# A change to a kernel

A Trainium2 kernel in Tile for eight cores. Each change is traced through the code before it is run; then its result is given, and at the end why.

## The inputs

From the reference program:

~~~python
D_MODEL = 1024
BATCH = 1
SEQ = 512
DEPTH = 2
GRID_W = 64
CTX_LEN = 256
EPS = 1e-6
N_MOD = 6
POOL_GROUPS = 4
POOL_GDIM = D_MODEL // 16
POOL_DIM = POOL_GROUPS * POOL_GDIM
POOL_WINDOWS = (2, 4, 8, 16)
SSD_HEADS = 4
SSD_HEAD_DIM = 64
SSD_INNER = SSD_HEADS * SSD_HEAD_DIM
SSD_GROUPS = 2
SSD_STATE = 64
SSD_CONV = 5
SSD_CHUNK = 128
SSD_DIRS = 2
SSD_XBC = SSD_INNER + 2 * SSD_GROUPS * SSD_STATE
SSD_PROJ = SSD_INNER + SSD_XBC + SSD_DIRS * SSD_HEADS
ATTN_HEADS = 4
ATTN_KV_HEADS = 2
HEAD_DIM = 128
ATTN_REP = ATTN_HEADS // ATTN_KV_HEADS
ATTN_DIM = ATTN_HEADS * HEAD_DIM
KV_DIM = ATTN_KV_HEADS * HEAD_DIM
ATTN_PROJ = ATTN_DIM + 2 * KV_DIM
Q_BLOCK = 128
ROPE_THETA = 10000.0
D_MIX = POOL_DIM + SSD_INNER + ATTN_DIM
D_IN = POOL_DIM + SSD_PROJ + ATTN_PROJ
D_FF = -(-(8 * D_MODEL) // (3 * 256)) * 256
kernel_name = 'hybrid_pool_ssd_gqa_dit_block'
_drawn_inputs = setup_float32
def setup_float32(seed: int = 0) -> dict:
    key = jax.random.key(0)
    ks = jax.random.split(key, 24)
    f32 = jnp.float32
    def nrm(k, shape, scale):
        return jax.random.normal(k, shape, f32) * scale
    dt0 = jnp.exp(jax.random.uniform(ks[13], (DEPTH, SSD_DIRS, SSD_HEADS), f32, math.log(1e-3), math.log(1e-1)))
    return {
        'x': nrm(ks[0], (BATCH, SEQ, D_MODEL), 1.0),
        'c': nrm(ks[1], (BATCH, D_MODEL), 1.0),
        'ctx': nrm(ks[2], (BATCH, CTX_LEN, D_MODEL), 1.0),
        'c_ctx': nrm(ks[3], (D_MODEL,), 1.0),
        'norm1_w': 1.0 + nrm(ks[4], (DEPTH, D_MODEL), 0.05),
        'norm2_w': 1.0 + nrm(ks[5], (DEPTH, D_MODEL), 0.05),
        'w_mod': nrm(ks[6], (DEPTH, D_MODEL, N_MOD * D_MODEL), 0.5 * D_MODEL ** -0.5),
        'b_mod': nrm(ks[7], (DEPTH, N_MOD * D_MODEL), 0.02),
        'w_in': nrm(ks[8], (DEPTH, D_MODEL, D_IN), D_MODEL ** -0.5),
        'pool_w': nrm(ks[9], (DEPTH, POOL_GROUPS, POOL_GDIM, POOL_GDIM), POOL_GDIM ** -0.5),
        'pool_scale': 1.0 + nrm(ks[10], (DEPTH, POOL_DIM), 0.1),
        'conv_w': nrm(ks[11], (DEPTH, SSD_CONV, SSD_XBC), SSD_CONV ** -0.5),
        'conv_b': nrm(ks[12], (DEPTH, SSD_XBC), 0.02),
        'dt_bias': dt0 + jnp.log(-jnp.expm1(-dt0)),
        'a_log': jnp.log(jax.random.uniform(ks[14], (DEPTH, SSD_DIRS, SSD_HEADS), f32, 1.0, 16.0)),
        'd_skip': 1.0 + nrm(ks[15], (DEPTH, SSD_DIRS, SSD_HEADS), 0.1),
        'ssd_norm_w': 1.0 + nrm(ks[16], (DEPTH, SSD_INNER), 0.05),
        'q_norm_w': 1.0 + nrm(ks[17], (DEPTH, HEAD_DIM), 0.05),
        'k_norm_w': 1.0 + nrm(ks[18], (DEPTH, HEAD_DIM), 0.05),
        'w_out': nrm(ks[19], (DEPTH, D_MIX, D_MODEL), D_MIX ** -0.5),
        'w1': nrm(ks[20], (DEPTH, D_MODEL, D_FF), D_MODEL ** -0.5),
        'w3': nrm(ks[21], (DEPTH, D_MODEL, D_FF), D_MODEL ** -0.5),
        'w2': nrm(ks[22], (DEPTH, D_FF, D_MODEL), D_FF ** -0.5),
    }
def setup_float32(seed=0):
    import zlib
    import numpy as np
    out = dict(_drawn_inputs(seed))
    spreads = {}
    factors = {'ctx': 4.852,
     'norm1_w': 3.055,
     'pool_scale': 2.761,
     'conv_b': 8.0,
     'd_skip': 8.0,
     'ssd_norm_w': 5.096,
     'q_norm_w': 8.0,
     'k_norm_w': 8.0}
    for name, (base, spread) in spreads.items():
        noise = np.random.default_rng([zlib.crc32(name.encode()), seed]).standard_normal(out[name].shape)
        drawn = base * np.exp(spread * noise) if base else spread * noise
        out[name] = jnp.asarray(drawn.astype(out[name].dtype))
    for name, factor in factors.items():
        out[name] = (out[name] * factor).astype(out[name].dtype)
    return out
def setup_inputs():
    return {k: jnp.asarray(v).astype(jnp.bfloat16) for k, v in setup_float32(0).items()}
~~~

## The kernel

This version passes the check below. Parts that the changes do not touch are left out, as marked.

~~~python
import numpy as np
import ml_dtypes
import concourse.bass as bass
from concourse import mybir
BF = mybir.dt.bfloat16
F32 = mybir.dt.float32
AF = mybir.ActivationFunctionType
OP = mybir.AluOpType
AX = mybir.AxisListType
GRP = [list(range(8))]
EPS = 1e-6
NEG = -1.0e30
TB_TRI, TB_SELC, TB_POOL = 0, 128, 256
TB_N = 256 + 480
TF_COS, TF_SIN, TF_TRI, TF_SEL, TF_OHB = 0, 128, 256, 384, 480
TF_N = 488
def input_shard_spec():
    ax = ("core_a", "core_b", "hbm")
    return {
        "x": (None, ax, None),
        "ctx": (None, ax, None),
        "c": (None, ax),
        "c_ctx": (ax,),
        "w_mod": (None, ax, None),
        "w1": (None, None, ax),
        "w3": (None, None, ax),
        "w2": (None, ax, None),
    }
def _slot_tokens():
    toks = []
    for half in range(2):
        toks += [("x", half * 32 + j) for j in range(32)]
        toks += [("c", half * 16 + j) for j in range(16)]
    return toks
# ... lines 35 to 92 left out
def xv(ap):
    return ap.rearrange("... (h t) -> ... h t", h=2)
def kernel(tc, ins, outs):
    nc = tc.nc
    pe, dve, act, gp, sp = nc.tensor, nc.vector, nc.scalar, nc.gpsimd, nc.sync
# ... lines 98 to 103 left out
    with contextlib.ExitStack() as es:
# ... lines 105 to 109 left out
        def psS(shape, dt=F32, tag="s", bufs=4):
            return ps.tile(shape, dt, name=tag, tag=tag, bufs=bufs)
        def psB(shape, dt=F32):
            return ps.tile(shape, dt, name="b", tag="b", bufs=2)
        def nosync(b, *aa):
            for a in aa:
                tc.add_manual_dep(b.ins, a.ins.name, mybir.DependencyInfo(
                    mybir.DependencyClass.NoSync, mybir.DependencyReason.DATA), reason="order")
        def gate(d, a):
            if a is not None:
                tc.add_manual_dep(d.ins, a.ins.name, mybir.DependencyInfo(
                    mybir.DependencyClass.Sync, mybir.DependencyReason.DATA), reason="gate")
        ET = mybir.EngineType
        es.enter_context(tc.manual_schedule(engines={ET.PE, ET.DVE, ET.Activation, ET.Pool}))
        chain, depth, hold = [], [4], [None]
        def stream(**kw):
            d = sp.dma_start(**kw)
            gate(d, hold[0])
            if len(chain) >= depth[0]:
                gate(d, chain[-depth[0]])
            chain.append(d)
            return d
        cc_ = cpool.tile([128, 2], BF, name="cc_")
        wmod = {0: wp.tile([128, 6144], BF, name="wmod0", tag="wmod")}
        xin = cpool.tile([96, 1024], BF, name="xin")
        ident = cpool.tile([128, 128], BF, name="ident")
        ones = cpool.tile([128, 128], BF, name="ones")
        onesd = cpool.tile([128, 128], BF, name="onesd")
        onesf = cpool.tile([128, 128], F32, name="onesf")
# ... lines 139 to 141 left out
        vst = cpool.tile([128, 2, 128], BF, name="vst")
# ... lines 143 to 156 left out
        def load_win(l, nm):
            for p in wpieces(l, nm):
                p()
        def wpieces(l, nm):
            dct, c0, c1 = {"wxb": (wxb, 512, 1032), "wkv": (wkv, 1544, 2056), "wq": (wq, 1032, 1544), "wpz": (wpz, 0, 512)}[nm]
            dct[l] = wp.tile([128, 8, c1 - c0], BF, name=nm, tag=nm)
            return [lambda j=j: stream(out=dct[l][:, j * 2:(j + 1) * 2],
                                       in_=ins["w_in"][l, j * 256:(j + 1) * 256, c0:c1].rearrange("(k p) n -> p k n", p=128))
                    for j in range(4)]
        hs_r, g_r = pid // 2, pid // 4
        pidv = nc.vector.partition_id()
        tf = cpool.tile([128, TF_N], F32, name="tf")
        qkw = cpool.tile([96, 2, 2, 128], BF, name="qkw")
        cwst = cpool.tile([6, 2, 256], BF, name="cwst")
        tb = cpool.tile([128, TB_N], BF, name="tb")
        hv = cpool.tile([128, 3, 16], BF, name="hv")
# ... lines 173 to 193 left out
        psc = cpool.tile([4, 2, 128], BF, name="psc")
        pwst = cpool.tile([64, 2, 4, 64], BF, name="pwst")
        def load_rest(g):
            hold[0] = g
            for c in tail:
                c()
            hold[0] = None
            sp.dma_start(out=psc[:, :, 0:64], in_=ins["pool_scale"][:, :].rearrange("l (j r) -> j l r", r=64))
            sp.dma_start(out=psc[:, :, 64:128], in_=ins["ssd_norm_w"][:, :].rearrange("l (j r) -> j l r", r=64))
            sp.dma_start(out=pwst[:], in_=ins["pool_w"][:, :, :, :].rearrange("l g c d -> c l g d"))
        wo, w13, w2 = {}, {}, {}
        def load_wo(l, part=7):
            if l not in wo:
                wo[l] = wp.tile([128, 8, 1024], BF, name="wo", tag="wo")
            W = ins["w_out"][l]
            if part & 1:
                stream(out=wo[l][0:64, 0:4], in_=W[0:256].rearrange("(j r) n -> r j n", r=64))
                stream(out=wo[l][64:128, 0:4], in_=W[256:512].rearrange("(j r) n -> r j n", r=64))
            if part & 2:
                stream(out=wo[l][:, 4:6], in_=W[512:768].rearrange("(j r) n -> r j n", r=128))
            if part & 4:
                stream(out=wo[l][:, 6:8], in_=W[768:1024].rearrange("(j r) n -> r j n", r=128))
        def load_w13(l, q, part=3):
            if l not in w13:
                w13[l] = wp.tile([128, 8, 2, 352], BF, name="w13", tag="w13")
            for j, n in enumerate(("w1", "w3")):
                if part >> j & 1:
                    stream(out=w13[l][:, 4 * q:4 * q + 4, j],
                           in_=ins[n][l, 512 * q:512 * q + 512].rearrange("(k p) n -> p k n", p=128))
        def load_w2(l):
            w2[l] = wp.tile([128, 3, 1024], BF, name="w2", tag="w2")
            stream(out=w2[l][:, 0:2], in_=ins["w2"][l, 0:256].rearrange("(j r) n -> r j n", r=128))
            stream(out=w2[l][0:96, 2], in_=ins["w2"][l, 256:352])
        def load_wmod(l, c0, c1):
            if l not in wmod:
                wmod[l] = wp.tile([128, 6144], BF, name="wmod1", tag="wmod")
            for c in range(c0, c1, 2048):
                stream(out=wmod[l][:, c:c + 2048], in_=ins["w_mod"][l][:, c:c + 2048])
        sc32 = cpool.tile([128, 2], F32, name="sc32")
        act.activation(sc32[:], cc_[:], AF.Silu)
        act.preload_act_table_set("natural_log_exp_and_others")
        sc4 = cpool.tile([128, 2, 2], BF, name="sc4")
        dve.tensor_copy(sc4[:, 0], sc32[:])
        dve.tensor_tensor(sc4[:, 1], sc32[:], sc4[:, 0], OP.subtract)
        modp = {}
        mod = {l: cpool.tile([128, 48, 2], F32, name=f"mod{l}") for l in range(2)}
        bcol = {}
        def vec_cols(l, p=None):
            if p is None:
                p = psS([128, 64], BF)[:]
                pe.transpose(p, vst[0:64, l], ident[0:64, 0:64])
            t = cpool.tile([128, 64], F32, name=f"bcol{l}")
            dve.tensor_copy(t[:], p)
            bcol[l] = t
        def mod_mm(l, t0, t1, nm, al=None, split=False):
# ... lines 249 to 253 left out
            snd0 = tp.tile([128, n, 2], F32, name="mods0")
            snd = cpool.tile([128, n, 2], F32, name=f"mods{nm}")
            modp[l, t0] = snd
            def fin():
                dve.tensor_copy(snd0[:], p[:, :, 0:2])
                dve.tensor_tensor(snd[:], snd0[:], p[:, :, 2:4], OP.add)
# ... lines 260 to 262 left out
        def mod_ex(l, t0, t1):
            n = t1 - t0
            snd = modp[l, t0]
            rcv = cpool.tile([128, 8, n * 2], F32, name="modr", tag="modr")
            with tc.collective(replica_groups=GRP, shared_outs=[rcv[:]], sems=1) as cc:
                cc.remote_dma_broadcast_einops(rcv[:], snd[:].rearrange("p a b -> p (a b)"), remote_sem=cc.sems[0],
                                               repeat="R p f -> S p R f")
                cc.wait_inc(cc.sems[0], 16, acquire=[rcv[:]])
            modp[l, t0] = rcv
        def mod_red(l, t0, t1):
            n = t1 - t0
            red = tp.tile([128, n * 2], F32, name="modred")
            dve.tensor_reduce(red[:], modp[l, t0][:].rearrange("p r f -> p f r"), axis=AX.X, op=OP.add)
            dve.tensor_tensor(mod[l][:, t0:t1], red[:].rearrange("p (a b) -> p a b", b=2),
                              bcol[l][:, t0:t1].unsqueeze(2).to_broadcast([128, n, 2]), OP.add)
        AS = {}
        def mod_as(l, which):
            sc = mod[l][:, (1 + 3 * which) * 8:(2 + 3 * which) * 8]
            A = cpool.tile([128, 8, 2], F32, name=f"A{l}{which}")
            nw = bcol[l][:, 48 + 8 * which:56 + 8 * which].unsqueeze(2).to_broadcast([128, 8, 2])
            t = tp.tile([128, 8, 2], F32, name="mtmp")
            dve.tensor_scalar(t[:], sc, 1.0, None, OP.add)
            dve.tensor_tensor(A[:], t[:], nw, OP.mult)
            AS[l, which] = (A, mod[l][:, 24 * which:24 * which + 8])
        epsc = cpool.tile([128, 1], F32, name="epsc")
        dve.memset(epsc[:], EPS)
        xsT = ap_.tile([128, 8, 96], F32, name="xsT")
        mod_mm(0, 0, 16, "0a")
        mod_ex(0, 0, 16)
        sq0 = ap_.tile([128, 8, 96], BF, name="sq0", tag="u0")
# ... lines 293 to 299 left out
        def rstd(out, in_, scale, nm):
            np_, sh = in_.shape[0], list(in_.shape)
            t = tp.tile([128] + sh[1:], F32, name=nm, bufs=1)
            act.activation(t[0:np_], in_, AF.Ln, scale=scale, bias=epsc[0:np_])
            act.activation(out, t[0:np_], AF.Exp, scale=-0.5)
        wrm = cpool.tile([128, 512], BF, name="wrm")
        gp.memset(wrm[:], 1.0)
        def warm(n):
            pw_ = psS([128, 512])
            for _ in range(n):
                pe.matmul(pw_[:], ident[:], wrm[:], start=True, stop=True)
        def warm_b(n):
            pw_ = psB([128, 512])
            for _ in range(n):
                pe.matmul(pw_[:], ident[:], wrm[:], start=True, stop=True)
        def stats(src, n, nsplit=1, sq=None):
            if sq is None:
                sq = tp.tile([128, 8, 96], BF, name="sq")
                m = 8 // nsplit
                for q in range(nsplit):
                    act.activation(sq[:, q * m:(q + 1) * m, 0:n], src[:, q * m:(q + 1) * m], AF.Square)
            pss = psS([128, 96])
            for k in range(8):
                pe.matmul(pss[:, 0:n], onesd[:], sq[:, k, 0:n], start=(k == 0), stop=(k == 7))
            rs = tp.tile([128, 96], F32, name="rs")
            rstd(rs[:, 0:n], pss[:, 0:n], 1.0, "rsl")
            return rs
# ... lines 327 to 341 left out
        def pre_k(src, T, T1, h, kk, A):
            ks = slice(4 * kk, 4 * kk + 4)
            H = T // 2
            for ci, a0, a1 in [(0, 0, 32)] + ([(1, 32, 48)] if H == 48 else []):
                if h is None:
                    v = lambda a: a[:, ks, 0:T].rearrange("p k (h t) -> p k h t", h=2)[:, :, :, a0:a1]
                    dve.tensor_tensor(v(T1), v(src), A[:, ks, ci].unsqueeze(2).unsqueeze(3).to_broadcast([128, 4, 2, a1 - a0]), OP.mult)
                else:
                    v = lambda a: a[:, ks, h * H + a0:h * H + a1]
                    dve.tensor_tensor(v(T1), v(src), A[:, ks, ci].unsqueeze(2).to_broadcast([128, 4, a1 - a0]), OP.mult)
        def fin_k(T1, H, h, kk, rs, S, dst):
            ks = slice(4 * kk, 4 * kk + 4)
            t1 = T1[:, ks, h * H:(h + 1) * H]
            dve.tensor_tensor(t1, t1, rs.unsqueeze(1).to_broadcast([128, 4, H]), OP.mult)
            for ci, a0, a1 in [(0, 0, 32)] + ([(1, 32, 48)] if H == 48 else []):
                dve.tensor_tensor(dst[:, ks, a0:a1], t1[:, :, a0:a1], S[:, ks, ci].unsqueeze(2).to_broadcast([128, 4, a1 - a0]), OP.add)
        def new_t1():
            return tp.tile([128, 8, 96], F32, name="t1", bufs=1)
        C6, S6, cw, cbias, hsel, scol, ncA, pscl = {}, {}, {}, {}, {}, {}, {}, {}
        def layer_consts(l):
            c2 = cpool.tile([96, 2, 128], F32, name="c2", tag="c2")
            s2 = cpool.tile([96, 2, 128], F32, name="s2", tag="s2")
            cos = tf[0:96, TF_COS:TF_COS + 128]
            sin = tf[0:96, TF_SIN:TF_SIN + 128].rearrange("p (a f t) -> p a f t", a=2, f=2)
            for j in range(2):
                w = qkw[:, j, l]
                gp.tensor_tensor(c2[:, j], cos, w, OP.mult)
                for hf in range(2):
                    w_ = w.rearrange("p (a f t) -> p a f t", a=2, f=2)[:, :, 1 - hf]
                    gp.tensor_tensor(s2[:, j].rearrange("p (a f t) -> p a f t", a=2, f=2)[:, :, hf], sin[:, :, hf], w_, OP.mult)
            C6[l], S6[l] = c2, s2
        def conv_consts(l):
# ... lines 374 to 376 left out
            cwc = cpool.tile([128, 16], F32, name=f"cwc{l}")
            cwb = cpool.tile([128, 2], BF, name=f"cwb{l}")
            cbs = cpool.tile([128, 2], F32, name=f"cbs{l}")
# ... lines 380 to 383 left out
            def pe_part():
                pcb = psS([128, 1])
                pe.matmul(pcb[:], tb[:, TB_SELC:TB_SELC + 128], cwb[:, 0:1], start=True, stop=True)
                return pcb
            def dve_part(pcb):
                cwm = cpool.tile([128, 2, 5, 128], BF, name="cwm", tag="cwm")
                for k in range(5):
                    (gp if l else dve).tensor_scalar(cwm[:, 0, k], ident[:], cwc[:, k:k + 1], None, OP.mult)
                for k in range(5):
                    (gp if l else dve).tensor_scalar(cwm[:, 1, k], tb[:, TB_SELC:TB_SELC + 128], cwc[:, 8 + k:9 + k], None, OP.mult)
                cw[l], cbias[l] = cwm, cbs
                hm = tp.tile([128, 3, 8], F32, name="hm")
                dve.tensor_tensor(hm[:], hv[:, :, l * 8:(l + 1) * 8],
                                  tf[:, TF_OHB:TF_OHB + 8].unsqueeze(1).to_broadcast([128, 3, 8]), OP.mult)
                h3 = cpool.tile([128, 3], F32, name=f"h3{l}")
# ... lines 399 to 401 left out
            def act_part():
                ea = cpool.tile([128, 1], F32, name=f"ea{l}")
                act.activation(ea[:], hsel[l][:, 1:2], AF.Exp)
                ncA[l] = ea
            return pe_part, dve_part, act_part
        def fold_consts():
            p = psS([128, 80], BF)
            for l in range(2):
                pe.transpose(p[:, 4 * l:4 * l + 4], psc[0:4, l], ident[0:4, 0:4])
            pe.transpose(p[:, 16:80], vst[0:64, 1], ident[0:64, 0:64])
            sc_ = cpool.tile([128, 8], F32, name="scol")
            dve.tensor_copy(sc_[:], p[:, 0:8])
            psl = cpool.tile([64, 8], F32, name="psl")
            dve.tensor_copy(psl[:], p[0:64, 0:8])
            for l in range(2):
                scol[l] = sc_[:, 4 * l:4 * l + 4]
                pscl[l] = psl[:, 4 * l:4 * l + 4]
            vec_cols(1, p[:, 16:80])
        xpad = ap_.tile([128, 2, 776], BF, name="xpad")
        gp.memset(xpad[:], 0.0)
        P_all = ap_.tile([128, 3, 8, 96], BF, name="P_all")
        gp.memset(P_all[:, 2], 0.0)
        nones = cpool.tile([128, 128], BF, name="nones")
        p3 = cpool.tile([128, 6, 128], BF, name="p3")
        gp.memset(p3[:], 0.0)
        gp.memset(nones[:], -1.0)
        Pst = ap_.tile([128, 6, 64], F32, name="Pst")
        gp.memset(Pst[:], 0.0)
        ysrc = ap_.tile([64, 8, 96], BF, name="ysrc")
        gp.memset(ysrc[:], 0.0)
        def table(name):
            act.preload_act_table_set(name)
        dirv = pidv % 2
        FW, BW = (4, 5, 0, 1, 2, 3), (5, 4, 3, 2, 1, 0)
        def blk(k):
            c = BW[k] - FW[k]
            return dirv * c + FW[k] if c > 0 else FW[k] - dirv * (-c)
        HL = (True, False)
# ... lines 440 to 442 left out
        hi = ap_.tile([128, 8, 96], BF, name="hi")
        lo = ap_.tile([128, 8, 96], BF, name="lo")
# ... lines 445 to 448 left out
        for l in range(2):
            last = l == 1
            A, S = AS[l, 0]
# ... lines 452 to 463 left out
            dts = ap_.tile([96, 8], F32, name="dts")
            W = wxb[l]
            if l == 0:
                xBs = ap_.tile([128, 8, 96], BF, name="xBs")
                Cs = ap_.tile([128, 96], BF, name="Cs")
# ... lines 469 to 499 left out
            xBr = ap_.tile([128, 8, 96], BF, name="xBr")
            Cr = ap_.tile([128, 8, 96], BF, name="Cr")
            dtr = ap_.tile([96, 8, 8], F32, name="dtr")
            with tc.collective(replica_groups=GRP, shared_outs=[xBr[:], Cr[:], dtr[:]], sems=3) as cc:
                s0, s1, s2 = cc.sems
                cc.remote_dma_broadcast_einops(xBr[:], xBs[:], remote_sem=s0, rearrange="R p S f -> S p R f")
                cc.remote_dma_broadcast_einops(Cr[:], Cs[:], remote_sem=s1, repeat="R p f -> S p R f")
                cc.remote_dma_broadcast_einops(dtr[:], dts[:], remote_sem=s2, repeat="R p f -> S p R f")
                cc.wait_inc(s2, 16, acquire=[dtr[:]])
                cc.wait_inc(s0, 16, acquire=[xBr[:]])
                cc.wait_inc(s1, 16, acquire=[Cr[:]])
            if l == 0:
                layer_consts(0)
            hls = (hi, lo) if HL[l] else (hi,)
            nh = len(hls)
            def proj(o, p, w, c0, c1, ks=range(8)):
                for k in ks:
                    pe.matmul(o, p[:, k], w[:, k, c0:c1], start=(k == 0 and p is hi), stop=(k == 7 and p is hls[-1]))
            sm = lambda nm, dt=F32, n=6: tp.tile([128, n], dt, name=nm, bufs=1)
# ... lines 519 to 525 left out
            pk = psS([96, 256])
            for p in hls:
                proj(pk[:], p, wkv[l], 0, 256)
            for j, src in enumerate((xBr, Cr)):
                v = src[:].rearrange("p r (h t) -> p (r h) t", h=2)
                gp.tensor_copy(xpad[:, j, 2:514].rearrange("p (a t) -> p a t", t=32), v[:, :, 0:32])
                gp.tensor_copy(xpad[:, j, 518:774].rearrange("p (a t) -> p a t", t=16), v[:, :, 32:48])
            ssk = tp.tile([96, 6], F32, name="ssk", bufs=1)
            sqk = tp.tile([96, 4, 128], F32, name="sqk", tag="t1", bufs=1)
            kcp = tp.tile([96, 2, 128], F32, name="kcp", bufs=1)
            qcp = tp.tile([96, 4, 128], F32, name="qcp", bufs=1)
            rk = tp.tile([96, 6], F32, name="rk", bufs=1)
            qkh = tp.tile([96, 6, 128], BF, name="qkh", bufs=1)
            qkl = tp.tile([96, 6, 128], BF, name="qkl", bufs=1)
            v5 = lambda a: a.rearrange("p h (a f t) -> p h a f t", a=2, f=2)
            def rope(eng, h0, n, src):
                j = 1 if h0 else 0
                r1 = tp.tile([96, n, 128], F32, name=f"r1{j}", tag=f"r{j}")
                r2 = tp.tile([96, n, 128], F32, name=f"r2{j}", tag=f"r{j}")
# ... lines 545 to 576 left out
            next(rq)
            rkk = rope(gp, 4, 2, kcp[:])
            next(rkk)
            next(rkk)
# ... lines 581 to 583 left out
            tms = ap_.tile([96, 8, 160], BF, name="tms")
            act.copy(tms[:, :, 0:128].rearrange("p (v r) c -> p v r c", v=2),
                     pv_[:].rearrange("p (v c) -> p v c", v=2).unsqueeze(2).to_broadcast([96, 2, 4, 128]))
            dto = tp.tile([96, 8, 8], F32, name="dto", bufs=1)
            dtt = tp.tile([96, 8], F32, name="dtt", bufs=1)
# ... lines 589 to 598 left out
            next(rq)
            vdt, ab, ex, ln, dt_, a_ = sm("vdt"), sm("abd"), sm("exd"), sm("lnd"), sm("dtd"), sm("ad")
            dve.tensor_scalar(vdt[:], pdt[:], hsel[l][:, 0:1], None, OP.add)
            dve.scalar_tensor_tensor(ab[:], vdt[:], -1.0, vdt[:], OP.mult, OP.max)
            act.activation(ex[:], ab[:], AF.Exp, scale=-1.0)
            act.activation(ln[:], ex[:], AF.Ln, bias=1.0)
            next(rq)
            dve.scalar_tensor_tensor(dt_[:], vdt[:], 0.0, ln[:], OP.max, OP.add)
            dve.tensor_scalar(a_[:], dt_[:], ncA[l][:, 0:1], -1.0, OP.mult, OP.mult)
            next(rkk)
            next(rkk)
            def conv(j, pc, part):
                c0, o, n = ((0, 0, 512), (512, 516, 256))[part]
                for k in range(5):
                    pe.matmul(pc[:, c0:c0 + n], cw[l][:, j, k], xpad[:, j, o + k:o + k + n], start=(k == 0), stop=(k == 4))
# ... lines 614 to 616 left out
            atq = ap_.tile([128, 8, 48 * nh], BF, name="atq", tag="u1")
            atk = [ap_.tile([128, 8, 96], BF, name=f"atk{j}") for j in range(nh)]
            def tr_q(j):
                pTq = psS([128, 4, 96], BF)
                for h in range(4):
                    pe.transpose(pTq[:, h], (qkh, qkl)[j][:, h], ident[0:96, 0:96])
                return lambda cp: cp(atq[:, :, 48 * j:48 * j + 48], pTq[:].rearrange("p h (f t) -> p (h f) t", f=2))
            def tr_k(j):
                pTk = psS([128, 2, 96], BF)
                for h in range(2):
                    pe.transpose(pTk[:, h], (qkh, qkl)[j][:, 4 + h], ident[0:96, 0:96])
                dve.tensor_copy(
                    atk[j][:].rearrange("p (v r) t -> p v r t", v=2), pTk[:].unsqueeze(2).to_broadcast([128, 2, 4, 96]))
# ... lines 630 to 635 left out
            c18 = tp.tile([128, 6, 3], BF, name="c18", bufs=1)
# ... lines 637 to 652 left out
            XB = ap_.tile([128, 768], BF, name="XB")
            Cc = ap_.tile([128, 768], BF, name="Cc")
            zs = ap_.tile([96, 256], F32, name="zs")
# ... lines 656 to 662 left out
            qc = ap_.tile([128, 2, 384], BF, name="qc", tag="hr00")
            akr = [ap_.tile([128, 8, 96], BF, name=f"akr{j}") for j in range(nh)]
            tmr = ap_.tile([96, 8, 160], BF, name="tmr", tag="hr10")
# ... lines 666 to 670 left out
            if l == 0:
                for j in range(nh):
                    jobs.append((qc[:, j, 256:384].rearrange("p (r t) -> p r t", t=16), atq[:, :, 48 * j + 32:48 * j + 48]))
            with tc.collective(replica_groups=GRP, shared_outs=[o for o, _ in jobs], sems=len(jobs)) as cc:
                for sem, (o, i_) in zip(cc.sems, jobs):
                    cc.remote_dma_broadcast_einops(o, i_, remote_sem=sem, rearrange="R p S f -> S p R f")
                for sem, (o, i_) in zip(cc.sems, jobs):
                    cc.wait_inc(sem, 16, acquire=[o])
            PT = ap_.tile([96, 8, 384], BF, name="PT", tag="u0")
            hold[0] = ca
            if l == 0:
                load_w13(l, 0, 2)
                load_w13(l, 1)
                load_wo(0, 3)
# ... lines 685 to 688 left out
            Xp = tp.tile([128, 6, 64], BF, name="Xp", bufs=1)
            Xd = tp.tile([128, 6, 64], BF, name="Xd", bufs=1)
            Bt = tp.tile([128, 6, 64], BF, name="Bt", bufs=1)
# ... lines 692 to 695 left out
            sc = 128.0 ** -0.5
            nq = 2 if last else 3
            sco = {}
            def scores(qt):
# ... lines 700 to 720 left out
            def smax(qt):
                mx = tp.tile([128, 1], F32, name=f"mx{qt}", bufs=1)
                dve.tensor_reduce(mx[:], sco[qt][0], axis=AX.XY, op=OP.max)
                nm = tp.tile([128, 1], F32, name=f"nm{qt}", bufs=1)
                i = dve.tensor_scalar(nm[:], mx[:], -sc, None, OP.mult)
                mxs[qt] = nm
                return i
            def sexp(qt):
                pv, Pd = sco[qt]
                rss[qt] = tp.tile([128, 1], F32, name=f"rs{qt}", bufs=1)
                act.activation(Pd, pv, AF.Exp, scale=sc, bias=mxs[qt][:, 0:1], accum_out=rss[qt][:])
            def sdiag(qt):
                rr = tp.tile([128, 1], F32, name=f"rr{qt}", bufs=1)
                dve.reciprocal(rr[:], rss[qt][:])
                dg = tp.tile([128, 128], BF, name=f"dg{qt}", bufs=1)
                dve.tensor_scalar(dg[:], ident[:], rr[:, 0:1], None, OP.mult)
                dgs[qt] = dg
            def transp(qt, engs):
                for q4 in range(2):
                    pTt = psS([96, 4, 128])
                    for r in range(4):
                        pe.matmul(pTt[:, r], P_all[:, qt, 4 * q4 + r], dgs[qt][:], start=True, stop=True)
                    cp = act.copy if engs[q4] == "a" else dve.tensor_copy
                    cp(PT[:, 4 * q4:4 * q4 + 4, qt * 128:(qt + 1) * 128], pTt[:])
# ... lines 745 to 763 left out
            E = tp.tile([128, 768], BF, name="E", tag="G", bufs=2)
            F = tp.tile([128, 768], BF, name="F", tag="G", bufs=2)
            for c0, c1 in ((0, 512), (512, 768)):
                act.activation(F[64:128, c0:c1], pFs[c0 // 512][64:128], AF.Exp)
            Cd = tp.tile([128, 768], BF, name="Cd", tag="sq")
# ... lines 769 to 779 left out
            Pb = tp.tile([128, 6, 64], BF, name="Pb", bufs=1)
            dve.tensor_copy(Pb[64:128], Pst[64:128])
            M = tp.tile([128, 768], BF, name="M", tag="sq")
            dve.tensor_tensor(M[:, 0:512], pSs[0][:], E[:, 0:512], OP.mult)
            dve.tensor_tensor(M[:, 512:768], pSs[1][:], E[:, 512:768], OP.mult)
            smax(1)
            ppz = psS([96, 512])
            for k in range(8):
                pe.matmul(ppz[:], hi[:, k], wpz[l][:, k, 0:512], start=(k == 0), stop=(k == 7))
            pys = [psS([64, 512]), psS([64, 256])]
            nb = 4 if last else 6
            yo = lambda i: pys[i // 4][:, (i % 4) * 128:(i % 4 + 1) * 128]
            for i in range(nb):
# ... lines 793 to 795 left out
            act.copy(tms[:, :, 128:160], ppz[:, 0:256].rearrange("p (s c) -> p s c", s=8))
            sexp(1)
            sdiag(0)
            zc = tp.tile([96, 256], F32, name="zc", bufs=1)
            ze = tp.tile([96, 256], F32, name="ze", bufs=1)
            act.copy(zc[:], ppz[:, 256:512])
            yv = ysrc[:].rearrange("p r (h t) -> p (r h) t", h=2)
            yi = dve.scalar_tensor_tensor(yv[:, :, 0:32], XB[0:64, 0:512].rearrange("p (a t) -> p a t", t=32),
                                          hsel[l][0:64, 2:3], pys[0][:].rearrange("p (a t) -> p a t", t=32), OP.mult, OP.add)
            if not last:
                yi = dve.scalar_tensor_tensor(yv[:, :, 32:48], XB[0:64, 512:768].rearrange("p (a t) -> p a t", t=16),
                                              hsel[l][0:64, 2:3], pys[1][:].rearrange("p (a t) -> p a t", t=16),
                                              OP.mult, OP.add)
            sdiag(1)
            dve.scalar_tensor_tensor(ze[:], zc[:], -1.0, zc[:], OP.mult, OP.max)
            ysr = ap_.tile([64, 8, 96], BF, name="ysr")
            plr = ap_.tile([96, 8, 32], BF, name="plr")
            with tc.collective(replica_groups=GRP, shared_outs=[ysr[:], tmr[:]], sems=2) as cc:
                cc.remote_dma_broadcast_einops(ysr[:], ysrc[:], remote_sem=cc.sems[0], rearrange="R p S f -> S p R f")
                cc.remote_dma_broadcast_einops(tmr[:], tms[:], remote_sem=cc.sems[1], rearrange="R p S f -> S p R f")
                cc.wait_inc(cc.sems[0], 16, acquire=[ysr[:]])
                cc.wait_inc(cc.sems[1], 16, acquire=[tmr[:]])
            aos = ap_.tile([128, 8, 48], BF, name="aos")
            def pv(qt, cp):
                qs = slice(qt * 128, (qt + 1) * 128)
                pO = psB([128, 128])
                for r in range(8):
                    pe.matmul(pO[:], tmr[:, r, 0:128], PT[:, r, qs], start=(r == 0), stop=(r == 7))
                n = 32 if qt < 2 else 16
                dst = aos[:, 4 * qt:4 * qt + 4, 0:32] if qt < 2 else aos[:, :, 32:48]
                return cp(dst, pO[:].rearrange("p (r t) -> p r t", t=n))
            transp(0, "ad")
            act.activation(ze[:], ze[:], AF.Exp, scale=-1.0)
            act.activation(ze[:], ze[:], AF.Ln, bias=1.0)
            if not last:
                scores(2)
                smax(2)
            dve.scalar_tensor_tensor(ze[:], zc[:], 0.0, ze[:], OP.min, OP.subtract)
            if not last:
                sexp(2)
            act.activation(ze[:], ze[:], AF.Exp)
            transp(1, "ad")
            warm_b(2)
            pg = psS([96, 4, 64])
# ... lines 840 to 842 left out
            if l == 0:
                mfin = mod_mm(0, 16, 48, "0b", psB, True)
                mb = cpool.tile([128, 8, 64], F32, name="modr", tag="modr")
            if last:
                pv(0, act.copy)
            pm = lambda m: tb[0:96, TB_POOL + 96 * m:TB_POOL + 96 * (m + 1)]
            pP = psS([96, 8, 32])
# ... lines 850 to 854 left out
            pe.matmul(pP[:, 7:8], pm(4), u[:, 7:8], start=False, stop=True)
            if not last:
                sdiag(2)
            pls = ap_.tile([96, 8, 32], BF, name="pls")
            pi = dve.tensor_copy(pls[:], pP[:])
            hold[0] = pi
            if l == 0:
                load_wo(0, 4)
            hold[0] = None
            dve.tensor_tensor(zs[:], zc[:], ze[:], OP.mult)
            gt = tp.tile([96, 256], F32, name="gt", tag="r1")
            if last:
                dve.tensor_tensor(gt[:], pg[:].rearrange("p h c -> p (h c)"), zs[:], OP.mult)
                av = pv(1, dve.tensor_copy)
            else:
                dve.tensor_tensor(gt[:], pg[:].rearrange("p h c -> p (h c)"), zs[:], OP.mult)
                if l == 0:
                    mfin()
                transp(2, "ad")
                pv(0, act.copy)
                warm_b(1)
            nt = 32 if last else 48
            T = 64 if last else 96
            aor = ap_.tile([128, 8, 48], BF, name="aor")
            with tc.collective(replica_groups=GRP, shared_outs=[plr[:]] + ([mb[:]] if l == 0 else [aor[:]]), sems=2) as cc:
                cc.remote_dma_broadcast_einops(plr[:], pls[:], remote_sem=cc.sems[0], rearrange="R p S f -> S p R f")
                if l == 0:
                    cc.remote_dma_broadcast_einops(mb[:], modp[0, 16][:].rearrange("p a b -> p (a b)"), remote_sem=cc.sems[1],
                                                   repeat="R p f -> S p R f")
                    modp[0, 16] = mb
                else:
                    cc.remote_dma_broadcast_einops(aor[:, :, 0:nt], aos[:, :, 0:nt], remote_sem=cc.sems[1],
                                                   rearrange="R p S f -> S p R f")
                cc.wait_inc(cc.sems[0], 16, acquire=[plr[:]])
                cc.wait_inc(cc.sems[1], 16, acquire=[mb[:] if l == 0 else aor[:]])
            gq = tp.tile([96, 256], F32, name="gq", tag="r1")
            gs = tp.tile([96, 2], F32, name="gs", bufs=1)
# ... lines 892 to 894 left out
            gr = tp.tile([96, 2], F32, name="gr", bufs=1)
            rstd(gr[:], gs[:], 1.0 / 128.0, "grl")
            if not last:
                pv(1, act.copy)
            if l == 0:
                fold_consts()
            if last:
                warm_b(2)
            stg = ap_.tile([96, 4, 64], BF, name="stg")
# ... lines 904 to 907 left out
            for j in range(4):
                pe.transpose(pp_[:, j], plr[:, 2 * j:2 * j + 2].rearrange("p a c -> p (a c)"), ident[0:96, 0:96])
            pooled = ap_.tile([64, 4, 96], BF, name="pooled")
            act.copy(pooled[:], pp_[:])
            if last:
                warm_b(3)
            else:
# ... lines 915 to 917 left out
                load_w2(0)
                hold[0] = None
                with tc.collective(replica_groups=GRP, shared_outs=[aor[:]], sems=1) as cc:
                    cc.remote_dma_broadcast_einops(aor[:, :, 0:nt], aos[:, :, 0:nt], remote_sem=cc.sems[0],
                                                   rearrange="R p S f -> S p R f")
                    cc.wait_inc(cc.sems[0], 16, acquire=[aor[:]])
            ppw = psS([64, 4, 96])
# ... lines 925 to 929 left out
            mx8 = ap_.tile([128, 4, 96], BF, name="mx8")
            for p0, src, scl in ((0, ppw[:], pscl[l]), (64, pmx[64:128], scol[l][64:128])):
                if last:
                    dve.tensor_tensor(mx8[p0:p0 + 64, :, 0:64].rearrange("p j (h t) -> p j h t", h=2),
                                      src.rearrange("p j (h t) -> p j h t", h=2)[:, :, :, 0:32],
# ... lines 935 to 943 left out
            if last:
                xs1 = ap_.tile([128, 8, 64], F32, name="xs1")
# ... lines 946 to 950 left out
            h2 = ap_.tile([128, 2, 8, 48], BF, name="h2")
# ... lines 952 to 955 left out
            for d in range(8):
                for n_, (f, r_) in enumerate(ph[1 - l]):
                    pe.matmul(pof(d), wo[l][:, f, d * 128:(d + 1) * 128], r_, start=False, stop=(n_ == 3 and d % 2 == 1))
                if d % 2:
                    q = d // 2
                    tg = tp.tile([128, 2, 96], F32, name="tg", bufs=4)
# ... lines 962 to 966 left out
                    def radd(eng, q=q, tg=tg, xo_=xo_):
                        if last:
                            eng.tensor_tensor(v(cur[:, 2 * q:2 * q + 2], 0, 32), v(tg[:, :, 0:T], 0, 32), v(xo_, 0, 32), OP.add)
                        else:
                            eng.tensor_tensor(xo_, xo_, tg[:], OP.add)
# ... lines 972 to 978 left out
            H = T // 2
# ... lines 980 to 987 left out
            NP = 8 * nt
            g2 = mod[l][:, 40:48]
            hrs = [[ap_.tile([128, 8, 4, nt], BF, name="hr", tag=f"hr{h}{kk}") for kk in range(2)] for h in range(2)]
            with tc.collective(replica_groups=GRP, shared_outs=[t[:] for hh in hrs for t in hh], sems=4) as cc:
# ... lines 992 to 994 left out
                for i in range(4):
                    cc.wait_inc(cc.sems[i], 16, acquire=[hrs[i // 2][i % 2][:]])
            warm(4)
            if l == 0:
# ... lines 999 to 1002 left out
            def ffn_up(half, hook=None):
                hr = hrs[half]
                G = tp.tile([128, 3, 384], BF, name="G", bufs=2)
                fns = (128, 128, 96)
                pp13 = {}
                def mm(f, wi, ks):
                    if ks[0] == 0:
                        pp13[f, wi] = psS([128, 384])
                    for k in ks:
                        pe.matmul(pp13[f, wi][0:fns[f], 0:NP], w13[l][:, k, wi, f * 128:f * 128 + fns[f]], hr[k // 4][:, :, k % 4],
                                  start=(k == 0), stop=(k == 7))
                def glu(f):
                    fn = fns[f]
                    p1, p3 = pp13[f, 0], pp13[f, 1]
                    sg = tp.tile([128, 384], BF, name="sg", bufs=2)
                    si = act.activation(sg[0:fn, 0:NP], p1[0:fn, 0:NP], AF.Silu)
                    if l == 0 and half == 0 and f == 0:
                        hold[0] = si
                        for nm in ("wxb", "wkv", "wq", "wpz"):
                            load_win(1, nm)
                        hold[0] = None
                        load_wo(1)
                    dve.tensor_tensor(G[0:fn, f, 0:NP], p3[0:fn, 0:NP], sg[0:fn, 0:NP], OP.mult)
                    if hook:
# ... lines 1027 to 1037 left out
                for f in fs:
                    for wi in range(2):
                        mm(f, wi, range(8))
                    glu(f)
                return G
            def ffn_down(half, G, hook=None):
                ys = ap_.tile([128, 2, 8, 4, nt], BF, name="ys", tag=f"u{half}")
# ... lines 1045 to 1062 left out
            def new_yr(half):
                yrs[half] = [ap_.tile([128, 8, 4 * nt], BF, name="yr", tag=f"hr{half}{c}") for c in range(2)]
                return [t[:] for t in yrs[half]]
            def rs_send(cc, sems, half, ys):
                for c in range(2):
                    cc.remote_dma_broadcast_einops(yrs[half][c][:], ys[:, c].rearrange("p r d t -> p r (d t)"),
                                                   remote_sem=sems[c], rearrange="R p S f -> S p R f")
            def rs_wait(cc, sems, half):
                for c in range(2):
                    cc.wait_inc(sems[c], 16, acquire=[yrs[half][c][:]])
            def ffn_rs(half, ys):
                with tc.collective(replica_groups=GRP, shared_outs=new_yr(half), sems=2) as cc:
                    rs_send(cc, cc.sems, half, ys)
                    rs_wait(cc, cc.sems, half)
            def ffn_add(half, c, src, xo):
                d0 = 4 * c
                cs_ = cur[:, d0:d0 + 4, H * half:H * half + H]
                if last:
                    dve.tensor_tensor(xo[:, d0:d0 + 4], src, cs_, OP.add)
                    return
                tg = tp.tile([128, 4, 48], F32, name="tg2", tag="tg", bufs=4)
                for ci, a0, a1 in ((0, 0, 32), (1, 32, 48)):
                    dve.tensor_tensor(tg[:, :, a0:a1], src[:, :, a0:a1],
                                      g2[:, d0:d0 + 4, ci].unsqueeze(2).to_broadcast([128, 4, a1 - a0]), OP.mult)
                dve.tensor_tensor(cs_, tg[:, :, 0:nt], cs_, OP.add)
            def ffn_red(half, c, xo):
                red = tp.tile([128, 4, nt], F32, name="red", tag="tg", bufs=4)
                dve.tensor_reduce(red[:].rearrange("p d t -> p (d t)"), yrs[half][c][:].rearrange("p r f -> p f r"),
                                  axis=AX.X, op=OP.add)
                ffn_add(half, c, red[:], xo)
            def ffn_sum(half, c, xo):
                pR = psS([128, 4, nt])
                for r in range(8):
                    pe.matmul(pR[:].rearrange("p d t -> p (d t)"), ident[:], yrs[half][c][:, r], start=(r == 0), stop=(r == 7))
                ffn_add(half, c, pR[:], xo)
            def new_xo():
                return tp.tile([128, 8, 32], BF, name="xo") if last else None
            def out_tr(xo, ot, c):
                po = psB([32, 4, 128], BF)
                for k in range(4):
                    pe.transpose(po[:, k], xo[:, 4 * c + k], ident[:])
                (act.copy if c else dve.tensor_copy)(ot[:], po[:].rearrange("p k c -> p (k c)"))
            def new_ot():
                return [tp.tile([32, 512], BF, name=f"ot{c}", tag="r0") for c in range(2)]
            def out_tiles(half):
                return [wp.tile([32, 8, 512], BF, name="orr", tag=t) for t in (("wkv", "wq"), ("wpz", "wxb"))[half]]
            def out_send(cc, c, sem, orr, ot):
                cc.remote_dma_broadcast_einops(orr[c][:], ot[c][:], remote_sem=sem, repeat="R p f -> S p R f")
            def out_dma(half, c, orr):
                ov = outs[0][0].rearrange("(r h t) d -> h t r d", h=2, t=32)
                sp.dma_start(out=ov[half][:, :, c * 512:(c + 1) * 512], in_=orr[c][:])
            c1 = {}
            def up0(f):
                if f == 0:
                    layer_consts(1)
                    c1["pe"], c1["dve"], c1["act"] = conv_consts(1)
                elif f == 1:
                    c1["dve"](c1["pe"]())
                    mod_red(1, 0, 48)
                    mod_as(1, 0)
                    mod_as(1, 1)
# ... lines 1124 to 1127 left out
            if not last:
                T1 = new_t1()
                def up1(f):
                    if f < 2:
                        ffn_red(0, f, None)
                        pre_k(xsT, 96, T1, 0, f, AS[1, 0][0])
# ... lines 1134 to 1136 left out
                hi = ap_.tile([128, 8, 96], BF, name="hi")
                A, S = AS[1, 0]
                xBs = ap_.tile([128, 8, 96], BF, name="xBs")
                Cs = ap_.tile([128, 96], BF, name="Cs")
                def evac1(h):
                    xd = xBs[:].rearrange("p (j m d) t -> p j m d t", j=2, m=2)
                    hs_ = slice(48 * h, 48 * h + 48)
                    for m in range(2):
                        dve.tensor_copy(xd[0:64, :, m, :, hs_], pxx[64 * m:64 * m + 64, :, hs_].unsqueeze(2).to_broadcast([64, 2, 2, 48]))
                        act.copy(xBs[64:128, 4 * m:4 * m + 4, hs_], pbc[64 * m:64 * m + 64, 0, hs_].unsqueeze(1).to_broadcast([64, 4, 48]))
                st1 = {}
                def dn1(d):
                    if d == 0:
                        st1["sq"] = tp.tile([128, 8, 96], BF, name="sq")
                        act.activation(st1["sq"][:, :, 0:48], hv48(xsT, 0), AF.Square)
                    elif d == 2:
                        st1["rs"] = stats(None, 48, sq=st1["sq"])
                    elif d in (4, 6):
                        fin_k(T1, 48, 0, d // 2 - 2, st1["rs"][:, 0:48], S, hv48(hi, 0))
# ... lines 1156 to 1168 left out
                sq = tp.tile([128, 8, 96], BF, name="sq")
# ... lines 1170 to 1187 left out
                rs = tp.tile([128, 96], F32, name="rs")
# ... lines 1189 to 1201 left out
            else:
# ... lines 1203 to 1208 left out
                with tc.collective(replica_groups=GRP, shared_outs=new_yr(1) + [orr[0][:], orr[1][:]], sems=4) as cc:
# ... lines 1210 to 1213 left out
                    for c in range(2):
                        cc.wait_inc(cc.sems[2 + c], 16, acquire=[orr[c][:]])
                for c in range(2):
                    out_dma(0, c, orr)
# ... lines 1218 to 1225 left out
                with tc.collective(replica_groups=GRP, shared_outs=[orr[0][:], orr[1][:]], sems=2) as cc:
                    for c in range(2):
                        out_send(cc, c, cc.sems[c], orr, ot1)
                    for c in range(2):
                        cc.wait_inc(cc.sems[c], 16, acquire=[orr[c][:]])
                for c in range(2):
                    out_dma(1, c, orr)
~~~

## The check

Each version is built for the chip and then run in the instruction-level simulator with its race detector on. The run must end, and the outputs must be finite and agree with the reference within bounds. A version can fail by a data race, a semaphore race, a deadlock, NaN or inf, wrong values, a read of memory that it has not written, or a refusal by the build. The simulator fills memory that was never written with NaN and refuses most reads of bytes that still belong to an earlier tile. Tile gives a tile its slot at its first write; tiles of one tag take their slots in the order in which the code first writes them, while other ready work may be reordered; a deadlock over slots is found when the kernel is built.

## Change 1, to the kernel above

~~~diff
--- before.py
+++ after.py
@@ -404,11 +404,13 @@
                 act.activation(ea[:], hsel[l][:, 1:2], AF.Exp)
                 ncA[l] = ea
             return pe_part, dve_part, act_part
-        def fold_consts():
+        def fold_pe():
             p = psS([128, 80], BF)
             for l in range(2):
                 pe.transpose(p[:, 4 * l:4 * l + 4], psc[0:4, l], ident[0:4, 0:4])
             pe.transpose(p[:, 16:80], vst[0:64, 1], ident[0:64, 0:64])
+            return p
+        def fold_dve(p):
             sc_ = cpool.tile([128, 8], F32, name="scol")
             dve.tensor_copy(sc_[:], p[:, 0:8])
             psl = cpool.tile([64, 8], F32, name="psl")
@@ -523,6 +525,7 @@
                 cc_dve(pcb0)
                 cc_act()
                 proj(pq[:], lo, wq[l], 0, 512)
+                pfold = fold_pe()
             pk = psS([96, 256])
             for p in hls:
                 proj(pk[:], p, wkv[l], 0, 256)
@@ -596,6 +599,8 @@
                 pe.matmul(pdt[32 * m:32 * m + 32, 4:6], tf[0:96, TF_SEL + 64:TF_SEL + 96],
                           dtt[:].rearrange("p (a b) -> p b a", b=4)[:, m], start=True, stop=True)
             next(rq)
+            if l == 0:
+                fold_dve(pfold)
             next(rq)
             vdt, ab, ex, ln, dt_, a_ = sm("vdt"), sm("abd"), sm("exd"), sm("lnd"), sm("dtd"), sm("ad")
             dve.tensor_scalar(vdt[:], pdt[:], hsel[l][:, 0:1], None, OP.add)
@@ -680,8 +685,7 @@
             hold[0] = ca
             if l == 0:
                 load_w13(l, 0, 2)
-                load_w13(l, 1)
-                load_wo(0, 3)
+                load_wo(0)
             hold[0] = None
             pX = psS([128, 6, 128], BF)
             for i in range(6):
@@ -793,12 +797,13 @@
                 pe.matmul(yo(i), Pb[64:128, i], Cd[64:128, i * 128:(i + 1) * 128], start=(i % 4 == 0), stop=False)
             for i in range(nb):
                 pe.matmul(yo(i), Xp[:, i], M[:, i * 128:(i + 1) * 128], start=False, stop=(i in (3, 5)))
-            act.copy(tms[:, :, 128:160], ppz[:, 0:256].rearrange("p (s c) -> p s c", s=8))
             sexp(1)
             sdiag(0)
+            act.copy(tms[:, :, 128:160], ppz[:, 0:256].rearrange("p (s c) -> p s c", s=8))
             zc = tp.tile([96, 256], F32, name="zc", bufs=1)
             ze = tp.tile([96, 256], F32, name="ze", bufs=1)
             act.copy(zc[:], ppz[:, 256:512])
+            gp.scalar_tensor_tensor(ze[:], zc[:], -1.0, zc[:], OP.mult, OP.max)
             yv = ysrc[:].rearrange("p r (h t) -> p (r h) t", h=2)
             yi = dve.scalar_tensor_tensor(yv[:, :, 0:32], XB[0:64, 0:512].rearrange("p (a t) -> p a t", t=32),
                                           hsel[l][0:64, 2:3], pys[0][:].rearrange("p (a t) -> p a t", t=32), OP.mult, OP.add)
@@ -807,7 +812,6 @@
                                               hsel[l][0:64, 2:3], pys[1][:].rearrange("p (a t) -> p a t", t=16),
                                               OP.mult, OP.add)
             sdiag(1)
-            dve.scalar_tensor_tensor(ze[:], zc[:], -1.0, zc[:], OP.mult, OP.max)
             ysr = ap_.tile([64, 8, 96], BF, name="ysr")
             plr = ap_.tile([96, 8, 32], BF, name="plr")
             with tc.collective(replica_groups=GRP, shared_outs=[ysr[:], tmr[:]], sems=2) as cc:
@@ -859,7 +863,7 @@
             pi = dve.tensor_copy(pls[:], pP[:])
             hold[0] = pi
             if l == 0:
-                load_wo(0, 4)
+                load_w13(l, 1)
             hold[0] = None
             dve.tensor_tensor(zs[:], zc[:], ze[:], OP.mult)
             gt = tp.tile([96, 256], F32, name="gt", tag="r1")
@@ -868,25 +872,22 @@
                 av = pv(1, dve.tensor_copy)
             else:
                 dve.tensor_tensor(gt[:], pg[:].rearrange("p h c -> p (h c)"), zs[:], OP.mult)
+                transp(2, "ad")
                 if l == 0:
                     mfin()
-                transp(2, "ad")
                 pv(0, act.copy)
                 warm_b(1)
             nt = 32 if last else 48
             T = 64 if last else 96
             aor = ap_.tile([128, 8, 48], BF, name="aor")
-            with tc.collective(replica_groups=GRP, shared_outs=[plr[:]] + ([mb[:]] if l == 0 else [aor[:]]), sems=2) as cc:
+            with tc.collective(replica_groups=GRP, shared_outs=[plr[:]] + ([aor[:]] if last else []), sems=1 + l) as cc:
                 cc.remote_dma_broadcast_einops(plr[:], pls[:], remote_sem=cc.sems[0], rearrange="R p S f -> S p R f")
-                if l == 0:
-                    cc.remote_dma_broadcast_einops(mb[:], modp[0, 16][:].rearrange("p a b -> p (a b)"), remote_sem=cc.sems[1],
-                                                   repeat="R p f -> S p R f")
-                    modp[0, 16] = mb
-                else:
+                if last:
                     cc.remote_dma_broadcast_einops(aor[:, :, 0:nt], aos[:, :, 0:nt], remote_sem=cc.sems[1],
                                                    rearrange="R p S f -> S p R f")
                 cc.wait_inc(cc.sems[0], 16, acquire=[plr[:]])
-                cc.wait_inc(cc.sems[1], 16, acquire=[mb[:] if l == 0 else aor[:]])
+                if last:
+                    cc.wait_inc(cc.sems[1], 16, acquire=[aor[:]])
             gq = tp.tile([96, 256], F32, name="gq", tag="r1")
             gs = tp.tile([96, 2], F32, name="gs", bufs=1)
             for g in range(2):
@@ -896,8 +897,6 @@
             rstd(gr[:], gs[:], 1.0 / 128.0, "grl")
             if not last:
                 pv(1, act.copy)
-            if l == 0:
-                fold_consts()
             if last:
                 warm_b(2)
             stg = ap_.tile([96, 4, 64], BF, name="stg")
@@ -915,12 +914,15 @@
                 av = pv(2, dve.tensor_copy)
                 hold[0] = av
                 load_wmod(1, 0, 6144)
-                load_w2(0)
                 hold[0] = None
-                with tc.collective(replica_groups=GRP, shared_outs=[aor[:]], sems=1) as cc:
+                with tc.collective(replica_groups=GRP, shared_outs=[aor[:], mb[:]], sems=2) as cc:
                     cc.remote_dma_broadcast_einops(aor[:, :, 0:nt], aos[:, :, 0:nt], remote_sem=cc.sems[0],
                                                    rearrange="R p S f -> S p R f")
+                    cc.remote_dma_broadcast_einops(mb[:], modp[0, 16][:].rearrange("p a b -> p (a b)"), remote_sem=cc.sems[1],
+                                                   repeat="R p f -> S p R f")
+                    modp[0, 16] = mb
                     cc.wait_inc(cc.sems[0], 16, acquire=[aor[:]])
+                    cc.wait_inc(cc.sems[1], 16, acquire=[mb[:]])
             ppw = psS([64, 4, 96])
             for j in range(4):
                 pe.matmul(ppw[:, j], pwst[:, l, j], pooled[:, j], start=True, stop=True)
@@ -1018,6 +1020,7 @@
                     si = act.activation(sg[0:fn, 0:NP], p1[0:fn, 0:NP], AF.Silu)
                     if l == 0 and half == 0 and f == 0:
                         hold[0] = si
+                        load_w2(0)
                         for nm in ("wxb", "wkv", "wq", "wpz"):
                             load_win(1, nm)
                         hold[0] = None
~~~

### Trace

1. The hunks in order.
 - `fold_consts` splits into `fold_pe` (one `psS` tile, tag "s") and `fold_dve` (`scol`, `psl`, `bcol[1]`).
 - `pfold = fold_pe()` follows the lo projection of `pq` in layer 0.
 - `fold_dve(pfold)` sits after the `pdt` matmuls, between two `next(rq)`.
 - `load_wo(0)` is whole and early; `load_w13(l, 1)` takes the place of `load_wo(0, 4)`.
 - The `tms[:, :, 128:160]` copy goes behind `sexp(1)`; the first write of `ze` moves from VectorE to GpSimd.
 - `mfin()` follows `transp(2)`.
 - The `plr` collective loses `mb` (`sems=1 + l`); the late call of `fold_consts` goes.
 - The layer-0 `aor` collective gains `mb` (2 semaphores).
 - `load_w2(0)` moves into `glu`.

2. PSUM tile of the fold. `p = psS([128, 80], BF)` is 160 bytes per partition, one bank of tag "s", which has 4 slots. Three transposes write columns 0:4, 4:8 and 16:80; reads are 0:8 and 16:80. Columns 8:16 are neither written nor read. The transposed output is bf16 in unit-stride runs of 4, 4 and 64 elements from even offsets, all whole 4-byte words, so the Trainium skill's rule on 2-byte transposes is met. Nothing accumulates in that bank.

3. Can the longer life of `pfold` jam tag "s"? The printed tiles around it are `pq`, `pcb`, `pfold`, `pk`, then `pv_` and `pdt`, whose allocation is left out. `pcb` is consumed by `cc_dve(pcb0)` ahead of the fold. With both in tag "s", the worst set is `pfold`, `pk`, `pv_`, `pdt`, four slots, provided `pq` is gone. The tile `qcp` of shape [96, 4, 128] exists to take `pq` to SBUF, `kcp` does the same for `pk`, and `rope(gp, 4, 2, kcp[:])` reads the SBUF copy. `tms` is filled from `pv_` before `dto` is made, so `pv_` is released ahead of `fold_dve` as well. The first `conv` and `tr_q` tiles come after `fold_dve`. No printed instruction between `fold_pe` and `fold_dve` needs a fifth live slot. The copies in 545 to 576 and the lines 589 to 598 are unseen; the printed lines show no cycle.

4. Are the sources of the fold written by then? `fold_pe` reads `psc`, `vst` and `ident`. `psc` is loaded in `load_rest`, behind the `tail` loads, and its call is in a left-out line. `tail` is also unseen. The fold follows `cc_dve(pcb0)`, which uses `hv`, `tf` and `tb`, and `layer_consts(0)`, which uses `qkw`; these constants are allocated next to `psc`, and the load function handles them as one batch. The printed lines do not place the call, and show nothing that puts it after the fold. Where it precedes, Tile adds the DMA wait.

5. Consumers of the fold. `scol[l]`, `pscl[l]` and `bcol[1]` are first read at `mx8` and at `mod_red(1, 0, 48)`, both after the new place. `pfold` is bound under `l == 0` and used under `l == 0`. The tiles made by `fold_dve` have their own names in `cpool`, so they take no slot from another tile. This closes.

6. Weight loads. `load_wo(0)` with `part=7` writes rows 0:64 and 64:128 of blocks 0:4, then 4:6 and 6:8: all of `wo[0]`. `load_w13(0, 0, 2)` writes j = 1 for k 0:4; `load_w13(0, 1)` writes both j for k 4:8, now gated by `pi`. The first read of that part is `mm` in `ffn_up`, far later, and Tile makes it wait for the DMA. `stream` gates each DMA only on `hold[0]` and on the fourth DMA before it, so every edge points backwards in the code. `pi` needs `pP` and no part of `w13`. No cycle forms.

7. Does `load_w2(0)` still come before its use? It is issued in `glu(0)` of half 0, gated on `si`, before the `load_win(1, …)` pieces. The use belongs to `ffn_down`, called with a `G` that `ffn_up` returns, so after the loads in code order. `si` needs `w13`, `hrs` and PSUM, not `w2`. Rows 0:128 of blocks 0 and 1, and rows 0:96 of block 2, match `fns = (128, 128, 96)`. The following `wxb`, `wkv`, `wq`, `wpz` loads depend on reads of layer 0 that come before `si`. The step ends with the order intact.

8. The GpSimd instruction. `gp.scalar_tensor_tensor(ze[:], zc[:], -1.0, zc[:], OP.mult, OP.max)` has output and inputs in SBUF, float32 [96, 256]. The Trainium skill bars GpSimd from PSUM only; `zc` is the SBUF copy of `ppz[:, 256:512]`. The skill does not list this operation for the engine either way. Both inputs start at partition 0. The value is |zc|, as before. `zc` is written by ScalarE and `ze` is next read by ScalarE's `Exp`; Tile orders both. On the Pool queue it precedes the `ysr`/`tmr` collective; it waits only for `zc`, which waits for `ppz` and `sexp(1)`, none of which needs that collective. Each Q7 core reads its own partitions, with no Pool producer right before them.

9. ScalarE reorder. `sexp(1)` needs `smax(1)`, issued before the `ppz` matmuls. The `ppz` slot is still freed by the `zc` copy, and no slot request on tag "s" falls between the swapped lines. `tms` columns 128:160 are written before the collective sends `tms`. Closed.

10. `mfin` after `transp(2)`. The accumulator of `mod_mm(0, 16, 48, "0b", psB, True)` sits in tag "b" with 2 slots. Between it and `mfin`, layer 0 opens no other `psB` tile: `transp` uses `psS`, and `pv(0)` and `warm_b(1)` come after `mfin`. VectorE does the q4 = 1 copy of `transp(2)`, then `mfin`; that copy depends on `P_all` and `dgs[2]`, made by the earlier `sdiag(2)`.

11. Collectives. Layer 0: `sems=1 + 0` gives one semaphore, `plr` uses index 0 with one wait of 16. Layer 1: two, `plr` and `aor`, two waits under `last`. The merged layer-0 one has two semaphores, two sends and two waits, both targets in `shared_outs`. `snd` is written by `mfin` before the send; `mb` [128, 8, 64] matches 32 × 2 floats repeated by 8.

12. Is `modp[0, 16]` read before the rebinding? `mod_red(0, 16, 48)` is in a left-out line. Between the old and new places the hidden lines are 892 to 894 and 904 to 907, around `gs` and `stg`; the diff itself shows 915 to 917. The gates from `mod` are needed only at `tg`, later than the merged collective. No printed read falls between. The next `modr` tile belongs to layer 1's modulation, after `mb`.

13. Weighing. No fault followed from the printed lines. The riskiest new access is PE holding `pfold` across `pk`, `pv_` and `pdt`, closed by `fold_dve(pfold)` before the `conv` tiles and by the `qcp` and `kcp` copies that release their banks. Remaining doubt lies in the unseen place of `load_rest`, of `mod_red(0, 16, 48)`, and in the GpSimd operation. The forecast is a pass.

Verdict before the run: it passes the check (chance of passing: 77 in 100).

### Result

The version was refused by the build.

~~~text
ValueError: I-750: Engine Pool is invalid for TensorScalarPtr instruction. Must be DVE. A scalar_tensor_tensor runs only on the Vector engine (DVE), and the compiler refuses the program. Use nc.vector.scalar_tensor_tensor
~~~

## Trying a fix

The build refuses a `scalar_tensor_tensor` placed on Pool: the message calls it a TensorScalarPtr instruction that must run on DVE. The only printed call of this form on that engine is the line the change added after the `zc` copy, `gp.scalar_tensor_tensor(ze[:], zc[:], -1.0, zc[:], OP.mult, OP.max)`. Step 8 left the engine's support open as a doubt and did not find the fault. Every other printed `scalar_tensor_tensor` is issued through `dve`. The repair has to compute max(-zc, zc) on an allowed engine before the `Exp` of `ze`. The engine name is the fault, not the earlier place, so the line stays ahead of the `yv` writes and goes to `dve`. A pair of GpSimd instructions would need a `max` there that no printed line uses.

~~~diff
--- before.py
+++ after.py
@@ -804,5 +804,5 @@
             ze = tp.tile([96, 256], F32, name="ze", bufs=1)
             act.copy(zc[:], ppz[:, 256:512])
-            gp.scalar_tensor_tensor(ze[:], zc[:], -1.0, zc[:], OP.mult, OP.max)
+            dve.scalar_tensor_tensor(ze[:], zc[:], -1.0, zc[:], OP.mult, OP.max)
             yv = ysrc[:].rearrange("p r (h t) -> p (r h) t", h=2)
             yi = dve.scalar_tensor_tensor(yv[:, :, 0:32], XB[0:64, 0:512].rearrange("p (a t) -> p a t", t=32),
~~~

The instruction is the one the kernel passed with, on the same engine, only earlier. VectorE now waits there for the `zc` copy, which follows `sexp(1)` and the `tms` copy on ScalarE. Those need `smax(1)` and `ppz`, both issued before, so no cycle arises and no PSUM slot is added. The refusal may have hidden a second fault in the unseen call of `load_rest`, the life of `pfold`, or the merged `mb` collective. A pass is more likely. Chance of passing: 82 in 100.

The patched version passed the check.

The pass confirms that the engine was the fault and that the early place of the line is accepted. The patch cures the fault. It gives up the move of this step to GpSimd: VectorE computes `ze` again and now waits for the `zc` copy before its `yv` writes. The older place behind `sdiag(1)` should also do, since the build's message names the engine and not the place, but it was not run with the other hunks. The other hunks passed only together, none tested alone, and the patched version was not run on a chip.

## Why change 1 failed

The rule comes from the build's message: a `scalar_tensor_tensor` is accepted on the Vector engine only, wherever its operands lie. Before the change the same |zc| was computed from the same two SBUF tiles through `dve`, which kept this line legal. The call stands in the layer loop under no condition, so it is emitted in both layers and no schedule avoids it.

On a chip. The build refuses this version, so no program exists and nothing reaches a chip.

The trace in hindsight. Step 8 went wrong. It left the operation itself unsettled for GpSimd and rested on what that engine may reach ("bars GpSimd from PSUM only"), on partitions and on ordering. Legal memory was taken as a legal opcode. Step 13 named the life of `pfold` as the riskiest point, listed "the GpSimd operation" only as remaining doubt and still forecast a pass.

The printed code gave a hint, though not a proof: the printed `gp` compute calls of the first kernel are `memset`, `tensor_copy`, `tensor_tensor` and `tensor_scalar`. The change was thus the first printed use of this operation on Pool, and the legality of that pair decided the case.

Step 12 says the gates from `mod` are needed "only at `tg`", a use that stands in left-out lines; that was assumed. Step 4 says the load function handles the constants "as one batch", which was assumed too: `load_rest` prints only the loads of `psc`, in two parts, and `pwst`, and `tail` is not shown. The patched version keeps the rest of the change and passed, so neither assumption led to a failure.

To carry over. When a change moves an instruction to another engine, check that the engine accepts that operation as well as its operands' memory; `scalar_tensor_tensor` is for the Vector engine only, and the build refuses it on GpSimd even with both inputs in SBUF.
